# A change to a kernel

A Trainium2 kernel in raw Bass. Each change is traced through the code before it is run; then its result is given, and at the end why.

## The inputs

From the reference program:

~~~python
D_MODEL = 1024
BATCH = 1
SEQ = 1024
DEPTH = 1
DEC_BATCH = 1
DEC_SEQ = 32
PAST_LEN = 1024
CHUNK = 64
N_HEADS = 16
N_KV_HEADS = 4
HEAD_DIM = 64
GROUP = N_HEADS // N_KV_HEADS
WINDOW = 128
N_BACK_CHUNKS = WINDOW // CHUNK
D_ATTN = N_HEADS * HEAD_DIM
D_KV = N_KV_HEADS * HEAD_DIM
D_LRU = D_MODEL
N_LRU_BLOCKS = 16
LRU_BLOCK = D_LRU // N_LRU_BLOCKS
LRU_C = 8.0
LRU_CONV_W = 4
D_FF = 3 * D_MODEL
FFN_CONV_W = 3
N_BRANCH = 2
D_IN = 2 * D_LRU + D_ATTN + 2 * D_KV + N_BRANCH * D_MODEL
IN_SPLITS = [D_LRU, 2 * D_LRU, 2 * D_LRU + D_ATTN, 2 * D_LRU + D_ATTN + D_KV, 2 * D_LRU + D_ATTN + 2 * D_KV]
EPS = 1e-6
NEG = -1e30
kernel_name = "hawk_swa_sink_convffn_stream"
~~~

The reference program's inputs, by name, type and shape:

~~~text
x_prompt: float32 [1, 1024, 1024]
x_sample: float32 [1, 32, 1024]
state_lru_conv: float32 [1, 1, 3, 1024]
state_lru_h: float32 [1, 1, 1024]
cache_k: float32 [1, 1, 128, 4, 64]
cache_v: float32 [1, 1, 128, 4, 64]
state_ffn_conv: float32 [1, 1, 2, 3072]
g_mix: float32 [1, 1024]
w_in: float32 [1, 1024, 5632]
b_gate: float32 [1, 2048]
w_lru_conv: float32 [1, 4, 1024]
b_lru_conv: float32 [1, 1024]
w_lru_a: float32 [1, 16, 64, 64]
b_lru_a: float32 [1, 1024]
w_lru_i: float32 [1, 16, 64, 64]
b_lru_i: float32 [1, 1024]
lru_lambda: float32 [1, 1024]
g_q: float32 [1, 64]
g_k: float32 [1, 64]
attn_sink: float32 [1, 16]
w_br_lru: float32 [1, 1024, 1024]
w_br_attn: float32 [1, 1024, 1024]
w_out: float32 [1, 1024, 1024]
g_ffn: float32 [1, 1024]
w_up: float32 [1, 1024, 6144]
w_ffn_conv: float32 [1, 3, 3072]
b_ffn_conv: float32 [1, 3072]
w_down: float32 [1, 3072, 1024]
~~~

## The kernel

This version passes the check below. Parts that the changes do not touch are left out, as marked.

~~~python
from contextlib import ExitStack
import concourse.bass as bass
import numpy as np
from concourse import mybir
F32 = mybir.dt.float32
F32R = mybir.dt.float32r
ACT = mybir.ActivationFunctionType
ALU = mybir.AluOpType
AXX = mybir.AxisListType.X
P = 128
DM, SEQ, DSEQ, PAD = 1024, 1024, 32, 4
NKV, HD, CHUNK, WIN = 4, 64, 64, 128
DFF = 3 * DM
KT = DM // P
FT = DFF // P
SMP = SEQ + PAD
T = SMP + DSEQ
CHUNKS = [(0, 354), (354, 354), (708, 352)]
NC = SEQ // CHUNK
EPS = 1e-6
LRU_HIST, FFN_HIST = 3, 2
# ... lines 22 to 24 left out
PAIR_B = PAIR_G + KT // 2
PAIR_R = PAIR_B + KT // 2
# ... lines 27 to 33 left out
def out_before(p):
    return 3 * (p if p <= PAIR_V else p - 1)
# ... lines 36 to 38 left out
Y_ACT = dict(R=out_before(PAIR_B))
Y_ACT["G0"] = Y_ACT["R"] + 3 * KT
X_DVE = dict(B=3, G0=3 + 3 * KT // 2)
X_DVE["O"] = X_DVE["G0"] + 3 * (KT - 1)
X_DVE["F"] = X_DVE["O"] + 3 * KT // 2
Y_DVE = dict(B=3, G0=3 + 3 * KT // 2)
# ... lines 45 to 50 stand in the diff
Y_END = Y_DVE["F"] + FFN_PARTS * (UP + DOWN)
VEC = {}
_at = 0
for _name, _n in (("bg_lru", KT), ("bg_att", KT), ("conv_w", 4 * KT), ("conv_b", KT), ("b_a", KT), ("b_i", KT), ("lam", KT),
                  ("g_mix", KT), ("g_ffn", KT), ("fconv_w", 3 * FT), ("fconv_b", FT), ("h0", KT), ("g_q", 1), ("g_k", 1),
                  ("sink_p", 8), ("sink_s", 4), ("conv0", LRU_HIST * KT), ("fconv0", FFN_HIST * FT)):
# ... lines 57 to 59 left out
class Count:
    def __init__(self, sem):
        self.sem, self.n, self.turns = sem, 0, []
# ... lines 63 to 67 left out
        for i, k, _ in self.turns:
# ... lines 69 to 72 left out
    def leave(self, trips):
        _, k, start = self.turns.pop()
        assert self.n - start == k, (self.n - start, k)
        self.n = start + k * trips
def build(nc, xT, W, wab, vecs, mats, kc, vc, yT, o_lconv, o_h, o_fconv, o_kp, o_ks, o_vp, o_vs):
    ctx = ExitStack()
    with ctx:
        def sem(name):
            return ctx.enter_context(nc.semaphore(name))
# ... lines 82 to 92 left out
        FULL = [P, KT, T]
        x_hi, _ = place("x_hi", FULL, F32R)
        x_lo, _ = place("x_lo", FULL, F32R)
# ... lines 96 to 98 left out
        resid = sb("resid", FULL, F32, at_c)
        sqsum = sb("sqsum", FULL, F32, at_d)
        merged = sb("merged", FULL, F32, at_e)
# ... lines 102 to 107 left out
        k_sq = [resid[:, 4, :], resid[:, 5, :]]
        kG = [merged[:, 4, :], merged[:, 7, :]]
        pt = sb("pt", [P, 2, 4 * P], F32, at_e + 6 * T * 4)
        kout = sb("kout", [P, 2, WIN + DSEQ], F32, at_e + (5 * T * 4 + 31) // 32 * 32)
        w_raw, w_hi, w_lo = [], [], []
# ... lines 113 to 119 left out
        ident, ones, bones = mat[:, 0, :], mat[:, 1, :], mat[:, 2, :]
        halfb = sb("halfb", [P, 4 * KT])
        lamc = sb("lamc", [P, 2, KT])
# ... lines 123 to 132 left out
        U = sb("U", [P, LRU_HIST + T], F32, tr)
        base[0] += gates_bytes
        FA = sb("FA", [P, T])
        FI = sb("FI", [P, T])
        FS = sb("FS", [P, T])
        XC = [sb(f"XC{i}", [P, 354]) for i in range(3)]
        wabs = sb("wabs", [P, 2, P])
        at = [tr]
        def ta(name, shape):
            size = 4 * int(np.prod(shape[1:]))
            t = sb(name, shape, F32, at[0])
            at[0] += (size + 31) // 32 * 32
            assert at[0] <= end
            return t
# ... lines 147 to 153 left out
        nrq = ta("nrq", [P, 2, 2, 2 * NC + 2])
        small = [ta(f"small{i}", [P, 6, 4]) for i in range(2)]
        at = [tr]
        GB = ta("GB", [P, FFN_HIST + T])
        GC = [ta(f"GC{i}", [P, 354]) for i in range(3)]
        GV = [ta(f"GV{i}", [P, 354]) for i in range(3)]
        at = [tr]
        nacc = ta("nacc", [P, T])
# ... lines 162 to 167 stand in the diff
        def V(name, i=0, n=1):
            a, _ = VEC[name]
            return vec[:, a + i:a + i + n]
        def VD(name, i, n=1):
            a, _ = VEC[name]
            return vec[:, bass.ds(i + a, n)]
        def row(t, k, c0, cn):
            if isinstance(k, int):
                return t[:, k, c0:c0 + cn]
            return t[:, bass.ds(k, 1), c0:c0 + cn].rearrange("p a n -> p (a n)")
        def cols(c0, n):
            return slice(c0, c0 + n) if isinstance(c0, int) else bass.ds(c0, n)
# ... lines 180 to 183 left out
        s_wab = sem("lru_gate_weights_loaded")
        wx_loaded, wy_loaded = sem("wx_loaded"), sem("wy_loaded")
        wx_ready, wy_ready = sem("wx_ready"), sem("wy_ready")
        w_hi_done = sem("w_hi_done")
        x_done, y_done = sem("x_done"), sem("y_done")
        x_act, y_act = sem("x_freed_by_act"), sem("y_freed_by_act")
        x_dve, y_dve = sem("x_freed_by_dve"), sem("y_freed_by_dve")
        act_c, dve_c = sem("act_chain"), sem("dve_chain")
# ... lines 192 to 206 stand in the diff
            sem(f"ffn_{x}") for x in ("history", "c0", "conv", "gelu", "hi", "lo"))
        s_out = sem("outputs_stored")
        s_own = [sem(f"own_{x}") for x in ("pool", "pe", "act")]
        block = ctx.enter_context(nc.Block())
        NB = NC + 1
# ... lines 212 to 234 left out
        SUMS_BANK, SUMS_COL = (6, 3), (0, 2 * P)
# ... lines 236 to 263 left out
        def _(sp):
            for n, (c0, cn) in enumerate(CHUNKS):
                for h in range(2):
                    kk = slice(h * KT // 2, (h + 1) * KT // 2)
                    sp.dma_start(resid[:, kk, c0:c0 + cn], xT[kk, :, c0:c0 + cn].rearrange("k p n -> p k n")).then_inc(s_x[2 * n + h], 16)
                if n == 1:
                    sp.dma_start(w_raw[1][:, :], W[1]).then_inc(wy_loaded, 16)
                if n == 0:
                    sp.dma_start(mat[:, :, :], mats).then_inc(s_vec, 16)
                    sp.dma_start(vec[:, :], vecs).then_inc(s_vec, 16)
                    sp.dma_start(w_raw[0][:, :], W[0]).then_inc(wx_loaded, 16)
            sp.wait_ge(n_lo, 3 * KT // 2)
            sp.wait_ge(n_lop, 3 * KT // 2)
            sp.dma_start(kcs[:, :, :], kc).then_inc(s_cache, 16)
            sp.dma_start(vcs[:, :], vc).then_inc(s_cache, 16)
            with sp.Fori(0, NPAIR - 1) as i:
                for s, (done, loaded) in enumerate(((x_done, wx_loaded), (y_done, wy_loaded))):
                    sp.wait_ge(done, i * 3 + 3)
                    sp.dma_start(w_raw[s][:, :], W[bass.ds(i * 2 + (2 + s), 1)].rearrange("a p n -> (a p) n")).then_inc(loaded, 16)
            sp.wait_ge(r_lo, START + 3 * KT)
            sp.dma_start(o_lconv, st_lconv[:, :, :, :]).then_inc(s_out, 16)
            sp.dma_start(o_h, st_h[:, :, :]).then_inc(s_out, 16)
            sp.wait_ge(f_lo, 3 * FT)
            sp.dma_start(o_fconv, st_fconv[:, :, :, :]).then_inc(s_out, 16)
            for k in range(KT):
                sp.wait_ge(x_dve if k % 2 == 0 else y_dve, (X_END if k % 2 == 0 else Y_END) - 3 * (KT // 2 - 1 - k // 2))
                sp.dma_start(yT[k], resid[:, k, :]).then_inc(s_out, 16)
            sp.wait_ge(s_out, 16 * (6 + 3 + KT))
        @block.gpsimd
        def _(pool):
            def split(p, slots=(0, 1)):
                for s in slots:
                    loaded, ready = ((wx_loaded, wx_ready), (wy_loaded, wy_ready))[s]
# ... lines 297 to 318 stand in the diff
        def _(pe):
            def chunk(s, n, hi, lo, before=None, to=None, ks=range(KT)):
                cc, cn = CHUNKS[n]
                out = bank[3 * s + n if to is None else to]
                for k in ks:
                    if before is not None:
                        before(k)
                    for j, (w, x) in enumerate(((w_hi, hi), (w_hi, lo), (w_lo, hi))):
                        last = nc.tensor.matmul(out[:, 0:cn], w[s][:, k * P:(k + 1) * P], x[:, k, cc:cc + cn],
                                                start=(k == 0 and j == 0), stop=(k == KT - 1 and j == 2))
                if ks[-1] == KT - 1:
                    last.then_inc(x_done if s == 0 else y_done, 1)
            def tile(s, i, p0, hi, lo, free=None, freed=None, before=None, after=None):
                pe.wait_ge(wx_ready if s == 0 else wy_ready, i + (p0 + 1))
                for n, (c0, cn) in enumerate(CHUNKS):
                    if free is not None:
                        pe.wait_ge(free, freed + (n - 2))
                    chunk(s, n, hi, lo, None if before is None else lambda k: before(n, k))
                    if after is not None:
                        after(n)
            def loop_tiles(p0, trips, hix, lox, hiy, loy, fx, x0, fy, y0):
                with pe.Fori(0, trips) as i:
                    tile(0, i, p0, hix, lox, fx, i * 3 + x0)
                    tile(1, i, p0, hiy, loy, fy, i * 3 + y0)
            def last_row(sem_, value):
                def before(n, k):
                    if k == KT - 1:
# ... lines 346 to 352 stand in the diff
                last.then_inc(n_ps, 1)
            def norm_spread(which, n):
                pe.wait_ge(n_dg, 3 * which + n + 1)
# ... lines 356 to 386 stand in the diff
                pe.wait_ge((x_act, y_act)[a], c + 1)
# ... lines 388 to 398 stand in the diff
                for k in range(4 * s, 4 * s + 4):
                    for j, (w, x) in enumerate(((w_hi, x_hi), (w_hi, x_lo), (w_lo, x_hi))):
                        last = nc.tensor.matmul(to[:, 0:2 * P], x[:, k, t0:t0 + P], w[s][:, (k % 4) * 2 * P:(k % 4 + 1) * 2 * P],
                                                start=(k == 0 and j == 0), stop=(k == KT - 1 and j == 2))
                return last
            def query_sums(a, b):
                for u in range(units_of(b)):
# ... lines 406 to 408 left out
                    last = nc.tensor.matmul(bank[SUMS_BANK[a]][:, at:at + 2], sq, bones[:, 0:P:HD], start=True, stop=True)
                if b == NC:
                    last.then_inc(a_qs, 1)
            def scores(g):
# ... lines 413 to 419 left out
                lo = max(0, b - 2) * CHUNK
                for u in range(units_of(b)):
                    for e in range(2):
                        rows = slice(64 * e, 64 * e + 64)
                        q = queries(q_rows[a], e, b, u)
                        if b == NC:
                            nc.tensor.matmul(bank[4 + e][:, 0:DSEQ], q, kG[a][rows, SMP:T], start=True, stop=True)
                            last = nc.tensor.matmul(bank[4 + e][:, DSEQ:DSEQ + WIN], q, kcs[rows, a, :], start=True, stop=True)
                        else:
                            n = keys_of(b)[1]
                            last = nc.tensor.matmul(bank[4 + e][:, u * 192:u * 192 + n], q, kG[a][rows, lo:lo + n], start=True, stop=True)
                last.then_inc(a_S, 1)
            def transposes(g):
# ... lines 433 to 436 left out
                for i, (c0, kn, _) in enumerate(groups_of(b)):
                    for v in range(2 * units_of(b)):
                        last = nc.tensor.transpose(bank[6 + i][0:kn, v * P:v * P + P], pr_of(b)[:, v, c0:c0 + kn], ident)
                last.then_inc(a_T, 1)
            def product(g):
# ... lines 442 to 447 left out
                for e in range(2):
                    ch = slice(a * P + 64 * e, a * P + 64 * e + 64)
                    for i, (_, kn, m) in enumerate(groups):
                        v = vcs[0:kn, ch] if m is None else vtok[0:kn, m, ch]
                        last = nc.tensor.matmul(bank[3][64 * e:64 * e + 64, 0:n], v, pt[0:kn, i, e * n:e * n + n],
                                                start=(i == 0), stop=(i == len(groups) - 1))
                last.then_inc(a_O, 1)
            def beside(s, p, n, ks):
                if ks[0] == 0:
                    if n == 0:
                        pe.wait_ge(wx_ready if s == 0 else wy_ready, p + 1)
                    if s == 1:
                        pe.wait_ge(x_act, out_before(p) + n + 1)
                    elif p == PAIR_Q1:
                        pe.wait_ge(v_free, 7 + n)
                    else:
                        pe.wait_ge(y_act, out_before(p) + n - 2)
                chunk(s, n, x_hi, x_lo, to=n, ks=ks)
            def fill(work):
# ... lines 467 to 484 stand in the diff
            for tt in range(6):
                pe.wait_ge(*((x_act, out_before(2) + tt + 1) if tt < 3 else (y_act, out_before(2) + tt - 2)))
                v_half(tt, 0)
            pe.wait_ge(wy_ready, PAIR_V + 1)
            for tt in range(3):
# ... lines 490 to 565 left out
            gated(PAIR_G0, "G0", gates_first, gates_later, last_row(r_lo, START + 3 * (KT - 1)))
            pe.wait_ge(m_lo, KT - 1)
            tile(0, 0, PAIR_O, x_hi, x_lo, x_dve, X_DVE["O"], before=last_row(m_lo, KT - 1))
            tile(1, 0, PAIR_O, x_hi, x_lo, y_dve, Y_DVE["O"])
            loop_tiles(PAIR_O + 1, KT // 2 - 2, x_hi, x_lo, x_hi, x_lo, x_dve, X_DVE["O"] + 3, y_dve, Y_DVE["O"] + 3)
            last_o = 3 * (KT // 2 - 1)
# ... lines 572 to 581 stand in the diff
                pair = f * PAIRS_PER_PART + j
                tile(0, pair, PAIR_F, x_hi, x_lo, x_act, f * UP + j * 3 + X_ACT["F"])
                tile(1, pair, PAIR_F, x_hi, x_lo, y_dve, f * (UP + DOWN) + j * 3 + Y_DVE["F"])
            def down(f):
                pe.wait_ge(f_lo, f * (3 * KT) + 3 * (KT - 1))
                pe.wait_ge(x_act, f * UP + (X_ACT["F"] + UP))
                pe.sem_inc(s_own[1], 1)
                with pe.Fori(0, KT // 2) as j:
                    pair = f * PAIRS_PER_PART + j
                    tile(0, pair, PAIR_F + KT, act_hi, act_lo, x_dve, f * DOWN + j * 3 + X_DVE["F"],
                         before=last_row(f_lo, f * (3 * KT) + 3 * (KT - 1)))
# ... lines 593 to 608 stand in the diff
            down(0)
            with pe.Fori(0, FFN_PARTS - 1) as i:
                f = i + 1
                pe.wait_ge(x_dve, f * DOWN + X_DVE["F"])
                pe.sem_inc(s_own[1], 1)
# ... lines 614 to 617 left out
        def _(act):
            A = nc.scalar.activation
            def wait(sem_, value):
                act.wait_ge(sem_, value)
                act.sem_inc(s_own[2], 1)
# ... lines 623 to 625 left out
            def norm_hi(which, n, ks=range(KT)):
                c0, cn = CHUNKS[n]
                for k in ks:
                    act.wait_ge(n_f32, KT * (3 * which + n) + k + 1)
                    A(x_hi[:, k, c0:c0 + cn], ntmp[k][:, 0:cn], ACT.Copy).then_inc(n_hi, 1)
            def squares(n):
                c0, cn = CHUNKS[n]
                for h in range(2):
                    kk = slice(h * KT // 2, (h + 1) * KT // 2)
                    act.wait_ge(s_x[2 * n + h], 16)
                    A(merged[:, kk, c0:c0 + cn], resid[:, kk, c0:c0 + cn], ACT.Square).then_inc(n_sq, 1)
            act.sem_inc(r_tanh, START)
# ... lines 638 to 652 stand in the diff
            A(halfb[:, 2 * KT:4 * KT], V("b_a", 0, 2 * KT), ACT.Copy, scale=0.5)
            def head_out(s, p, n, to, square, b):
                c0, cn = CHUNKS[n]
                act.wait_ge(x_done if s == 0 else y_done, 3 * p + n + 1)
                A(to[:, c0:c0 + cn], bank[b][:, 0:cn], ACT.Copy)
                A(square[:, c0:c0 + cn], bank[b][:, 0:cn], ACT.Square).then_inc(x_act if s == 0 else y_act, 1)
            def key_root(a, c):
                c0, cn = CHUNKS[c]
                m = 3 * a + c
                act.wait_ge(h_ps, m + 1)
                if m > 2:
                    act.wait_ge(h_rdy, m - 2)
                A(irms[:, c0:c0 + cn], bank[6 + m % 2][:, 0:cn], ACT.Sqrt, bias=epsc[:, 0:1], scale=1.0 / HD).then_inc(h_rt, 1)
# ... lines 666 to 672 left out
            def exps(g):
# ... lines 674 to 676 left out
                for v in range(nu):
                    e, u = (v // 2, v % 2) if nu == 4 else (v, 0)
                    A(pr_of(b)[:, v, at:at + keys], bank[4 + e][:, u * 192:u * 192 + keys], ACT.Exp,
                      bias=sm[:, 1, v:v + 1], scale=rq[:, a, e, 2 * b + u:2 * b + u + 1], accum_out=sm[:, 4, v:v + 1])
                act.wait_ge(a_sink, g + 1)
                A(sm[:, 3, 0:nu], sm[:, 2, 0:nu], ACT.Exp).then_inc(a_exp, 1)
            def att_hi(g):
# ... lines 684 to 686 left out
                A(c_hi[:, 4 * a:4 * a + 4, columns(b)], bank[3][:, 0:4 * cn].rearrange("p (t r) -> p r t", r=4),
                  ACT.Copy).then_inc(a_hi, 1)
            def gate_out(s, p, n):
                c0, cn = CHUNKS[n]
                j = GATES[2 * (p - PAIR_G) + s]
# ... lines 692 to 702 stand in the diff
                        r_ = 2 * (p - 1) + s
                        head_out(s, p, n, q_rows[0][:, :, r_], q_sq[0][:, :, r_], 3 * s + n)
            for tt in range(6):
                v_out(tt)
# ... lines 707 to 744 left out
            def first_gate(p0, half0):
                for n, (c0, cn) in enumerate(CHUNKS):
                    act.wait_ge(x_done, 3 * p0 + n + 1)
                    A(GG[n][:, 0:cn], bank[n][:, 0:cn], ACT.Tanh, bias=halfb[:, half0:half0 + 1], scale=0.5).then_inc(x_act, 1)
            def gates(p0, half0, stage):
                with act.Fori(0, KT - 1) as i:
                    for n, (c0, cn) in enumerate(CHUNKS):
                        wait(y_done, i * 3 + (3 * p0 + n + 1))
                        wait(x_dve, i * 3 + (X_DVE[stage] + n + 1))
                        A(GG[n][:, 0:cn], bank[3 + n][:, 0:cn], ACT.Tanh, bias=halfb[:, bass.ds(i + (half0 + 1), 1)],
                          scale=0.5).then_inc(y_act, 1)
# ... lines 756 to 781 stand in the diff
            def lru_gelu(j):
                for n, (c0, cn) in enumerate(CHUNKS):
                    wait(y_done, j * 3 + (3 * PAIR_R + n + 1))
                    A(row(sqsum, j, c0, cn), bank[3 + n][:, 0:cn], ACT.Gelu_apprx_tanh).then_inc(y_act, 1)
            def lru_hi(j):
                for n, (c0, cn) in enumerate(CHUNKS):
                    wait(r_z, j * 3 + (n + 1))
                    A(row(c_hi, j, c0, cn), FA[:, c0:c0 + cn], ACT.Copy).then_inc(r_hi, 1)
            load_wab(0)
# ... lines 791 to 813 stand in the diff
            with act.Fori(0, KT - 1) as k:
                wait(m_mrg, k * 3 + 3)
                A(row(x_hi, k, 0, T), row(merged, k, 0, T), ACT.Copy, scale=0.5).then_inc(m_hi, 1)
            for n, (c0, cn) in enumerate(CHUNKS):
                act.wait_ge(m_mrg, 3 * (KT - 1) + n + 1)
                A(row(x_hi, KT - 1, c0, cn), row(merged, KT - 1, c0, cn), ACT.Copy, scale=0.5).then_inc(m_hi, 1)
# ... lines 820 to 832 left out
            last = KT // 2 - 1
# ... lines 834 to 846 left out
            with act.Fori(0, FFN_PARTS) as f:
                with act.Fori(0, KT) as j:
# ... lines 849 to 855 left out
                    for n, (c0, cn) in enumerate(CHUNKS):
                        wait(y_dve, used + (n - 2))
                        A(GC[n][:, 0:cn], GB[:, FFN_HIST + c0:FFN_HIST + c0 + cn], ACT.Identity,
                          bias=VD("fconv_b", ft), scale=VD("fconv_w", ft * 3 + 2)).then_inc(f_c0, 1)
# ... lines 860 to 866 left out
        def _(dve):
            D = nc.vector
            ch = Count(dve_c)
            def link(ins):
                ch.inc(ins)
                dve.wait_ge(dve_c, ch.value())
            def norm_scale(which, n):
                root, y, m, t = (nst[:, i, 6 * n:6 * n + 6] for i in range(4))
                dve.wait_ge(n_rt, 3 * which + n + 1)
                link(D.reciprocal(y, root))
                D.tensor_scalar(m, bank[n][:, 0:6], -0.5 / DM, -0.5 * EPS, ALU.mult, ALU.add)
                link(D.tensor_tensor(t, y, y, ALU.mult))
                link(D.tensor_tensor(t, t, m, ALU.mult))
                link(D.scalar_tensor_tensor(y, t, 1.5, y, ALU.add, ALU.mult))
                for b in range(3):
                    last = D.tensor_scalar(dg[:, 3 * n + b, :], ident, y[:, 2 * b:2 * b + 1], None, ALU.mult)
                last.then_inc(n_dg, 1)
# ... lines 884 to 889 stand in the diff
                    D.tensor_tensor(x_lo[:, k, c0:c0 + cn], ntmp[k][:, 0:cn], x_hi[:, k, c0:c0 + cn].bitcast(F32),
# ... lines 891 to 914 stand in the diff
                c0, cn = CHUNKS[c]
                ck = slice(c0, c0 + cn)
                dve.wait_ge(h_rt, 3 * a + c + 1)
                link(D.reciprocal(irms[:, ck], irms[:, ck]))
                link(D.scalar_tensor_tensor(kG[a][:, ck], kG[a][:, ck], V("g_k"), irms[:, ck], ALU.mult, ALU.mult))
                if c == 2:
                    D.tensor_copy(kout[:, a, 0:WIN], kG[a][:, SEQ - WIN:SEQ])
                    link(D.tensor_copy(kout[:, a, WIN:WIN + DSEQ], kG[a][:, SMP:T]))
# ... lines 923 to 945 left out
            def normalise(g):
# ... lines 947 to 951 left out
                for v in range(nu):
                    last = D.tensor_scalar(pr_of(b)[:, v, at:at + keys], pr_of(b)[:, v, at:at + keys], sm[:, 5, v:v + 1], None, ALU.mult)
# ... lines 954 to 1032 left out
            def lru_history(j):
                dve.wait_ge(x_act, j * 3 + (X_ACT["R"] + 3))
                for r, c0 in enumerate((SEQ, T)):
                    D.tensor_copy(st_lconv[:, cols(j, 1), r, :].rearrange("p a n -> p (a n)"), U[:, c0:c0 + LRU_HIST])
                D.tensor_copy(U[:, SMP:SMP + LRU_HIST], VD("conv0", j * LRU_HIST, LRU_HIST)).then_inc(r_fix, 1)
            def lru_conv(j, n):
                c0, cn = CHUNKS[n]
                dve.wait_ge(r_x0, j * 3 + (n + 1))
                for tap in (2, 1, 0):
                    ins = D.scalar_tensor_tensor(XC[n][:, 0:cn], U[:, tap + c0:tap + c0 + cn], VD("conv_w", j * 4 + tap),
                                                 XC[n][:, 0:cn], ALU.mult, ALU.add)
# ... lines 1044 to 1056 stand in the diff
                D.tensor_tensor_scan(FI[:, 0:SEQ], FA[:, 0:SEQ], FI[:, 0:SEQ], 0.0, ALU.mult, ALU.add)
                D.memset(FI[:, SEQ:SMP], 0.0)
                D.tensor_tensor_scan(FI[:, SMP:T], FA[:, SMP:T], FI[:, SMP:T], VD("h0", j), ALU.mult, ALU.add).then_inc(r_h, 1)
                dve.wait_ge(r_h, j + 1)
                for r, c0 in enumerate((SEQ - 1, T - 1)):
                    D.tensor_copy(st_h[:, cols(j, 1), r:r + 1].rearrange("p a n -> p (a n)"), FI[:, c0:c0 + 1])
                for n, (c0, cn) in enumerate(CHUNKS):
                    dve.wait_ge(y_act, j * 3 + (Y_ACT["R"] + n + 1))
                    D.tensor_tensor(FA[:, c0:c0 + cn], FI[:, c0:c0 + cn], row(sqsum, j, c0, cn), ALU.mult).then_inc(r_z, 1)
            def lru_lo(j):
                for n, (c0, cn) in enumerate(CHUNKS):
                    dve.wait_ge(r_hi, j * 3 + (n + 1))
                    D.tensor_tensor(row(d_lo, j, c0, cn), FA[:, c0:c0 + cn], row(c_hi, j, c0, cn).bitcast(F32),
                                    ALU.subtract).then_inc(r_lo, 1)
            lru_history(0)
            for n in range(3):
                lru_conv(0, n)
# ... lines 1074 to 1087 stand in the diff
                c0, cn = CHUNKS[n]
                D.scalar_tensor_tensor(GV[n][:, 0:cn], GG[n][:, 0:cn], 1.0, banks[n][:, 0:cn], ALU.add, ALU.mult).then_inc(freed, 1)
                dve.wait_ge(freed, Y_DVE["G0"] + n + 1 if freed is y_dve else j * 3 + (X_DVE["G0"] + n + 1))
                D.tensor_tensor(row(merged, j, c0, cn), row(merged, j, c0, cn), GV[n][:, 0:cn], ALU.add).then_inc(m_mrg, 1)
            joins(PAIR_G0, "G0", join_lru)
# ... lines 1093 to 1129 left out
            with dve.Fori(0, FFN_PARTS) as f:
                ch.enter(f, 3 * KT)
                with dve.Fori(0, KT) as j:
# ... lines 1133 to 1139 left out
                    for n, (c0, cn) in enumerate(CHUNKS):
                        dve.wait_ge(f_c0, ft * 3 + (n + 1))
                        for tap in (1, 0):
                            ins = D.scalar_tensor_tensor(GC[n][:, 0:cn], GB[:, tap + c0:tap + c0 + cn], VD("fconv_w", ft * 3 + tap),
# ... lines 1144 to 1175 left out
    rows = cat([np.arange(HD) + HD * h for h in order])
# ... lines 1177 to 1247 left out
~~~

## The check

Each version is built for the chip and then run in the instruction-level simulator with its race detector on. The run must end, and the outputs must be finite and agree with the reference within bounds. A version can fail by a data race, a semaphore race, a deadlock, NaN or inf, wrong values, a read of memory that it has not written, or a refusal by the build. The simulator fills memory that was never written with NaN and refuses most reads of bytes that still belong to an earlier tile.

## Change 1, to the kernel above

~~~diff
--- before.py
+++ after.py
@@ -45,6 +45,10 @@
 Y_DVE["O"] = Y_DVE["G0"] + 3
 Y_DVE["F"] = Y_DVE["O"] + 3 * KT // 2
 START = 4
+POOL_ROWS = [(3, 5, 7), (1, 3, 5, 7), (1, 3, 5, 7), (), (1, 3, 5, 7), (1, 3, 5, 7)]
+def lo_done(m, k):
+    on_pool = k in POOL_ROWS[m]
+    return on_pool, sum((j in POOL_ROWS[i]) == on_pool for i in range(m + 1) for j in range(KT) if i < m or j <= k)
 NORM_BLOCKS = [(n, min(P * b, cn - P)) for n, (_, cn) in enumerate(CHUNKS) for b in range(3)]
 UP, DOWN = 3 * KT, 3 * KT // 2
 X_END = X_DVE["F"] + FFN_PARTS * DOWN
@@ -162,6 +166,7 @@
         nst = ta("nst", [P, 4, 2 * len(NORM_BLOCKS)])
         dg = ta("dg", [P, len(NORM_BLOCKS), P])
         ntmp = [ta(f"ntmp{i}", [P, 354]) for i in range(KT)]
+        zeros = ta("zeros", [P, 512])
         bankpair = [ctx.enter_context(nc.psum_tensor(f"banks{b}", [P, 2, 512], F32)) for b in range(4)]
         bank = [bankpair[b // 2][:, b % 2, :] for b in range(8)]
         XB, YB = bank[0:3], bank[3:6]
@@ -192,15 +197,16 @@
         s_eps, s_exp_lam, s_lamc = sem("eps_set"), sem("exp_lambda"), sem("lambda_ready")
         n_sq, n_acc, n_ps, n_rt, n_dg, n_bc, n_f32, n_hi, n_lo = (
             sem(f"norm_{x}") for x in ("squares", "summed", "psum", "root", "diagonals", "broadcast", "f32", "hi", "lo"))
-        n_lop, s_zero = sem("norm_lo_by_pool"), sem("zeros_set")
+        n_lop, n_accp, s_zero = sem("norm_lo_by_pool"), sem("norm_summed_by_pool"), sem("zeros_set")
+        n_part = sem("norm_partial_sums")
         h_ps, h_rt, h_rdy = (sem(f"heads_norm_{x}") for x in ("psum", "root", "ready"))
         a_sink = sem("att_sink_less_top")
         v_done, v_free = sem("v_done"), sem("v_freed")
         a_kc, a_qs, a_qrt, a_S, a_stat, a_exp, a_nrm, a_T, a_ev, a_O, a_hi, a_lo = (
             sem(f"att_{x}") for x in ("cached_k_scaled", "q_sums", "q_roots", "scores", "stats", "exp", "normalised", "transposed",
                                       "p_copied", "out", "hi", "lo"))
-        r_fix, r_x0, r_xc, r_ps, r_tanh, r_sqa, r_om, r_root, r_h, r_z, r_hi, r_lo = (
-            sem(f"lru_{x}") for x in ("history", "x0", "xc", "psum", "tanh", "a_squared", "one_minus_a2", "root", "h",
+        r_fix, r_x0, r_xc, r_ps, r_tanh, r_in, r_sqa, r_om, r_root, r_h, r_z, r_hi, r_lo = (
+            sem(f"lru_{x}") for x in ("history", "x0", "xc", "psum", "tanh", "inputs", "a_squared", "one_minus_a2", "root", "h",
                                       "z", "hi", "lo"))
         m_mrg, m_hi, m_lo = sem("merged"), sem("merged_hi"), sem("merged_lo")
         f_fix, f_c0, f_conv, f_gelu, f_hi, f_lo = (
@@ -297,22 +303,46 @@
                     pool.wait_ge(loaded, p * 16 + 16)
                     if not isinstance(p, int):
                         pool.sem_inc(s_own[0], 1)
-                    nc.gpsimd.tensor_scalar(w_hi[s][:, :], w_raw[s][:, :], 1.0, 0.0, ALU.mult, ALU.add).then_inc(w_hi_done, 1)
-                    pool.wait_ge(w_hi_done, p * 2 + (s + 1))
-                    nc.gpsimd.tensor_tensor(w_lo[s][:, :], w_raw[s][:, :], w_hi[s][:, :].bitcast(F32), ALU.subtract).then_inc(ready, 1)
-            def norm(which):
-                for n, (c0, cn) in enumerate(CHUNKS):
-                    for k in range(1, KT, 2):
-                        pool.wait_ge(n_hi, KT * (3 * which + n) + k + 1)
-                        nc.gpsimd.tensor_tensor(x_lo[:, k, c0:c0 + cn], ntmp[k][:, 0:cn],
-                                                x_hi[:, k, c0:c0 + cn].bitcast(F32), ALU.subtract).then_inc(n_lop, 1)
-            nc.gpsimd.memset(nacc[:, 0:512], 0.0).then_inc(s_zero, 1)
+                    quarters = [slice(q * DM // 4, (q + 1) * DM // 4) for q in range(4)]
+                    for q in quarters:
+                        nc.gpsimd.tensor_scalar(w_hi[s][:, q], w_raw[s][:, q], 1.0, 0.0, ALU.mult, ALU.add).then_inc(w_hi_done, 1)
+                    pool.wait_ge(w_hi_done, p * 8 + 4 * (s + 1))
+                    for q in quarters:
+                        last = nc.gpsimd.tensor_tensor(w_lo[s][:, q], w_raw[s][:, q], w_hi[s][:, q].bitcast(F32), ALU.subtract)
+                    last.then_inc(ready, 1)
+            def norm_lo(which, n, k):
+                c0, cn = CHUNKS[n]
+                pool.wait_ge(n_hi, KT * (3 * which + n) + k + 1)
+                nc.gpsimd.tensor_tensor(x_lo[:, k, c0:c0 + cn], ntmp[k][:, 0:cn],
+                                        x_hi[:, k, c0:c0 + cn].bitcast(F32), ALU.subtract).then_inc(n_lop, 1)
+            def x_sums():
+                c0, cn = CHUNKS[2]
+                ck, part = slice(c0, c0 + cn), 0
+                pool.wait_ge(n_sq, 6)
+                for half in (4, 2, 1):
+                    for k in range(half):
+                        if half == 4 and k < len(POOL_ROWS[0]):
+                            norm_lo(0, 0, POOL_ROWS[0][k])
+                        if half == 1:
+                            pool.wait_ge(n_part, 6)
+                            nc.gpsimd.tensor_tensor(nacc[:, ck], merged[:, 0, ck], merged[:, 1, ck], ALU.add).then_inc(n_accp, 1)
+                        else:
+                            if half == 2:
+                                pool.wait_ge(n_part, 4)
+                            nc.gpsimd.tensor_tensor(merged[:, k, ck], merged[:, k, ck], merged[:, k + half, ck], ALU.add).then_inc(n_part, 1)
+            nc.gpsimd.memset(zeros[:, :], 0.0).then_inc(s_zero, 1)
+            pool.wait_ge(n_acc, START + 2)
             split(0)
-            norm(0)
+            x_sums()
+            for n in (1, 2):
+                for k in POOL_ROWS[n]:
+                    norm_lo(0, n, k)
             with pool.Fori(0, PAIR_F - 1) as i:
                 split(i + 1)
             split(PAIR_F)
-            norm(1)
+            for n in (1, 2):
+                for k in POOL_ROWS[3 + n]:
+                    norm_lo(1, n, k)
             with pool.Fori(0, NPAIR - PAIR_F - 1) as i:
                 split(i + (PAIR_F + 1))
         @block.tensor
@@ -346,7 +376,6 @@
                         pe.wait_ge(sem_, value + (n + 1))
                 return before
             def norm_sums(which, n):
-                pe.wait_ge(n_acc, START + 3 * KT + n + 1)
                 for b, (_, off) in enumerate(NORM_BLOCKS[3 * n:3 * n + 3]):
                     c0 = CHUNKS[n][0] + off
                     last = nc.tensor.matmul(bank[n][:, 2 * b:2 * b + 2], nacc[:, c0:c0 + P], ones[:, 0:2], start=True, stop=True)
@@ -356,31 +385,25 @@
                 for b, (_, off) in enumerate(NORM_BLOCKS[3 * n:3 * n + 3]):
                     last = nc.tensor.matmul(bank[6 + n % 2][:, off:off + P], ones, dg[:, 3 * n + b, :], start=True, stop=True)
                 last.then_inc(n_bc, 1)
-            def normed(which, n):
+            def normed(which, n, ahead=0):
                 def before(k):
-                    done, each = (n_lo, n_lop)[k % 2], KT // 2 * (3 * which + n) + k // 2 + 1
-                    pe.wait_ge(done, each)
+                    for j in range(k, k + ahead + 1) if k == 0 else (k + ahead,) if k + ahead < KT else ():
+                        on_pool, done = lo_done(3 * which + n, j)
+                        pe.wait_ge(n_lop if on_pool else n_lo, done)
                 return before
-            def square_sums(n):
-                for h in range(2):
-                    pe.wait_ge(n_sq, 2 * n + h + 1)
-                    for k in range(h * KT // 2, (h + 1) * KT // 2):
-                        for b, (_, off) in enumerate(NORM_BLOCKS[3 * n:3 * n + 3]):
-                            c0 = CHUNKS[n][0] + off
-                            last = nc.tensor.matmul(bank[n][:, 2 * b:2 * b + 2], merged[:, k, c0:c0 + P], ones[:, 0:2],
-                                                    start=(k == 0 and b == 0), stop=(k == KT - 1 and b == 2))
-                last.then_inc(n_ps, 1)
             def warm_up(n):
                 for _ in range(n):
-                    nc.tensor.matmul(bank[7][:, 0:512], nacc[:, 0:P], nacc[:, 0:512], start=True, stop=True)
+                    nc.tensor.matmul(bank[7][:, 0:512], zeros[:, 0:P], zeros[:, :], start=True, stop=True)
             pe.wait_ge(s_zero, 1)
-            warm_up(6)
+            warm_up(7)
             pe.wait_ge(s_vec, 32)
-            square_sums(0)
+            pe.wait_ge(n_acc, START + 2)
+            norm_sums(0, 0)
             warm_up(2)
             norm_spread(0, 0)
-            square_sums(1)
             warm_up(1)
+            pe.wait_ge(n_acc, START + 3)
+            norm_sums(0, 1)
             def key_sum(a, c):
                 c0, cn = CHUNKS[c]
                 m = 3 * a + c
@@ -388,11 +411,6 @@
                 if m > 1:
                     pe.wait_ge(h_rt, m - 1)
                 nc.tensor.matmul(bank[6 + m % 2][:, 0:cn], bones, k_sq[a][:, c0:c0 + cn], start=True, stop=True).then_inc(h_ps, 1)
-            def key_sums(a):
-                def before(n, k):
-                    for c in ((0, 1) if (n, k) == (0, 0) else (2,) if (n, k) == (0, KT // 2) else ()):
-                        key_sum(a, c)
-                return before
             def v_half(tt, s):
                 t0 = tt * P if tt < SEQ // P else T - P
                 to = bank[tt % 6]
@@ -467,18 +485,21 @@
                 for (s, p, n), ks in work:
                     beside(s, p, n, ks)
             pe.wait_ge(wx_ready, 1)
-            chunk(0, 0, x_hi, x_lo, normed(0, 0))
+            chunk(0, 0, x_hi, x_lo, normed(0, 0, 2))
             norm_spread(0, 1)
             pe.wait_ge(wy_ready, 1)
             chunk(1, 0, x_hi, x_lo)
-            square_sums(2)
-            chunk(0, 1, x_hi, x_lo, normed(0, 1))
+            chunk(0, 1, x_hi, x_lo, normed(0, 1, 2))
+            pe.wait_ge(n_accp, 1)
+            norm_sums(0, 2)
+            chunk(1, 1, x_hi, x_lo)
             norm_spread(0, 2)
-            chunk(1, 1, x_hi, x_lo)
-            chunk(0, 2, x_hi, x_lo, normed(0, 2))
+            chunk(0, 2, x_hi, x_lo, normed(0, 2, 2))
             chunk(1, 2, x_hi, x_lo)
-            tile(0, 0, 1, x_hi, x_lo, x_act, out_before(1), before=key_sums(0))
-            tile(1, 0, 1, x_hi, x_lo, y_act, out_before(1), before=key_sums(1))
+            for a, c in ((0, 0), (0, 1), (0, 2), (1, 0), (1, 1)):
+                key_sum(a, c)
+            tile(0, 0, 1, x_hi, x_lo, x_act, out_before(1), before=lambda n, k: key_sum(1, 2) if (n, k) == (0, 0) else None)
+            tile(1, 0, 1, x_hi, x_lo, y_act, out_before(1))
             tile(0, 0, 2, x_hi, x_lo, x_act, out_before(2))
             tile(1, 0, 2, x_hi, x_lo, y_act, out_before(2))
             pe.wait_ge(wx_ready, PAIR_V + 1)
@@ -572,10 +593,12 @@
             tile(0, 0, PAIR_F - 1, x_hi, x_lo, x_dve, X_DVE["O"] + last_o)
             def norm_begins(n, k):
                 if (n, k) == (1, KT - 3):
+                    pe.wait_ge(n_acc, START + 3 * KT + 1)
                     norm_sums(1, 0)
                 elif (n, k) == (2, 3):
                     norm_spread(1, 0)
                 elif (n, k) == (2, KT - 1):
+                    pe.wait_ge(n_acc, START + 3 * KT + 2)
                     norm_sums(1, 1)
             tile(1, 0, PAIR_F - 1, x_hi, x_lo, y_dve, Y_DVE["O"] + last_o, before=norm_begins)
             def up(f, j):
@@ -593,16 +616,17 @@
                     tile(1, pair, PAIR_F + KT, act_hi, act_lo, y_dve, f * (UP + DOWN) + j * 3 + (Y_DVE["F"] + UP))
             pe.wait_ge(x_dve, X_DVE["F"])
             pe.wait_ge(wx_ready, PAIR_F + 1)
-            chunk(0, 0, x_hi, x_lo, normed(1, 0))
+            chunk(0, 0, x_hi, x_lo, normed(1, 0, 2))
+            pe.wait_ge(n_acc, START + 3 * KT + 3)
             norm_sums(1, 2)
             norm_spread(1, 1)
             pe.wait_ge(wy_ready, PAIR_F + 1)
             pe.wait_ge(y_dve, Y_DVE["F"])
             chunk(1, 0, x_hi, x_lo)
-            chunk(0, 1, x_hi, x_lo, normed(1, 1))
+            chunk(0, 1, x_hi, x_lo, normed(1, 1, 2))
             norm_spread(1, 2)
             chunk(1, 1, x_hi, x_lo)
-            chunk(0, 2, x_hi, x_lo, normed(1, 2))
+            chunk(0, 2, x_hi, x_lo, normed(1, 2, 2))
             chunk(1, 2, x_hi, x_lo)
             with pe.Fori(0, KT - 1) as j:
                 up(0, j + 1)
@@ -638,15 +662,14 @@
             act.wait_ge(s_eps, 1)
             A(warm[:, :], epsc[:, 0:1], ACT.Sqrt)
             squares(0)
+            squares(1)
             norm_root(0, 0)
-            squares(1)
+            squares(2)
             norm_hi(0, 0, range(0, 2))
             norm_root(0, 1)
             norm_hi(0, 0, range(2, KT))
-            squares(2)
-            norm_hi(0, 1, range(0, 4))
+            norm_hi(0, 1)
             norm_root(0, 2)
-            norm_hi(0, 1, range(4, KT))
             norm_hi(0, 2)
             act.wait_ge(s_vec, 32)
             A(halfb[:, 0:2 * KT], V("bg_lru", 0, 2 * KT), ACT.Copy, scale=0.5)
@@ -692,11 +715,12 @@
                 act.wait_ge(x_done if s == 0 else y_done, 3 * p + n + 1)
                 A(merged[:, j, c0:c0 + cn], bank[n][:, 0:cn], ACT.Tanh, bias=halfb[:, KT + j:KT + j + 1],
                   scale=0.5).then_inc(x_act if s == 0 else y_act, 1)
-            for s, n in ((0, 0), (1, 0), (0, 1), (1, 1), (0, 2), (1, 2)):
+            for s, n in ((0, 0), (1, 0), (0, 1), (1, 1), (0, 2)):
                 head_out(s, 0, n, kG[s], k_sq[s], 3 * s + n)
-            for a in range(2):
-                for c in range(3):
-                    key_root(a, c)
+            for a, c in ((0, 0), (0, 1), (0, 2), (1, 0), (1, 1)):
+                key_root(a, c)
+            head_out(1, 0, 2, kG[1], k_sq[1], 5)
+            key_root(1, 2)
             for p in (1, 2):
                 for s in range(2):
                     for n in range(3):
@@ -756,26 +780,25 @@
             def load_wab(j):
                 src = wab[j] if isinstance(j, int) else wab[bass.ds(j, 1)].rearrange("a p m n -> (a p) m n")
                 act.dma_start(wabs[:, :, :], src).then_inc(s_wab, 16)
-            def lru_u(j):
-                for n, (c0, cn) in enumerate(CHUNKS):
-                    wait(x_done, j * 3 + (3 * PAIR_R + n + 1))
-                    A(U[:, LRU_HIST + c0:LRU_HIST + c0 + cn], bank[n][:, 0:cn], ACT.Copy).then_inc(x_act, 1)
-            def lru_x0(j):
-                wait(r_fix, j + 1)
-                for n, (c0, cn) in enumerate(CHUNKS):
-                    A(XC[n][:, 0:cn], U[:, LRU_HIST + c0:LRU_HIST + c0 + cn], ACT.Identity,
-                      bias=VD("conv_b", j), scale=VD("conv_w", j * 4 + 3)).then_inc(r_x0, 1)
-            def lru_decay(j):
-                for n, (c0, cn) in enumerate(CHUNKS):
-                    ck = slice(c0, c0 + cn)
-                    wait(r_ps, j * 3 + (n + 1))
-                    A(FA[:, ck], bank[6][:, 0:cn], ACT.Tanh, bias=halfb[:, cols(j + 2 * KT, 1)], scale=0.5)
-                    A(FI[:, ck], bank[7][:, 0:cn], ACT.Tanh, bias=halfb[:, cols(j + 3 * KT, 1)], scale=0.5).then_inc(r_tanh, 1)
-                    wait(r_tanh, j * 3 + (START + n + 1))
-                    A(row(resid, j, c0, cn), FA[:, ck], ACT.Tanh, bias=lamc[:, 0, cols(j, 1)], scale=lamc[:, 0, cols(j, 1)])
-                    A(FA[:, ck], FA[:, ck], ACT.Exp, bias=lamc[:, 1, cols(j, 1)], scale=lamc[:, 1, cols(j, 1)]).then_inc(act_c, 1)
-                    wait(act_c, j * 3 + (n + 2))
-                    A(FS[:, ck], FA[:, ck], ACT.Square).then_inc(r_sqa, 1)
+            def lru_u(j, n):
+                c0, cn = CHUNKS[n]
+                wait(x_done, j * 3 + (3 * PAIR_R + n + 1))
+                A(U[:, LRU_HIST + c0:LRU_HIST + c0 + cn], bank[n][:, 0:cn], ACT.Copy).then_inc(x_act, 1)
+            def lru_x0(j, n):
+                c0, cn = CHUNKS[n]
+                A(XC[n][:, 0:cn], U[:, LRU_HIST + c0:LRU_HIST + c0 + cn], ACT.Identity,
+                  bias=VD("conv_b", j), scale=VD("conv_w", j * 4 + 3)).then_inc(r_x0, 1)
+            def lru_decay(j, n):
+                c0, cn = CHUNKS[n]
+                ck = slice(c0, c0 + cn)
+                wait(r_ps, j * 3 + (n + 1))
+                A(FA[:, ck], bank[6][:, 0:cn], ACT.Tanh, bias=halfb[:, cols(j + 2 * KT, 1)], scale=0.5)
+                A(FI[:, ck], bank[7][:, 0:cn], ACT.Tanh, bias=halfb[:, cols(j + 3 * KT, 1)], scale=0.5).then_inc(r_tanh, 1)
+                wait(r_tanh, j * 3 + (START + n + 1))
+                A(row(resid, j, c0, cn), FA[:, ck], ACT.Tanh, bias=lamc[:, 0, cols(j, 1)], scale=lamc[:, 0, cols(j, 1)])
+                A(FA[:, ck], FA[:, ck], ACT.Exp, bias=lamc[:, 1, cols(j, 1)], scale=lamc[:, 1, cols(j, 1)]).then_inc(act_c, 1)
+                wait(act_c, j * 3 + (n + 2))
+                A(FS[:, ck], FA[:, ck], ACT.Square).then_inc(r_sqa, 1)
             def lru_root(j):
                 act.wait_ge(r_om, j * 3 + 3)
                 A(FS[:, :], FS[:, :], ACT.Sqrt, scale=0.25).then_inc(r_root, 1)
@@ -791,23 +814,35 @@
             act.wait_ge(y_dve, Y_DVE["G0"])
             act.wait_ge(s_out, 16 * 6)
             act.wait_ge(s_lamc, 1)
-            lru_u(0)
-            lru_x0(0)
+            for n in range(3):
+                lru_u(0, n)
+            act.wait_ge(r_fix, 1)
+            for n in range(3):
+                lru_x0(0, n)
             lru_gelu(0)
             with act.Fori(0, KT - 1) as j:
+                wait(r_xc, j * 3 + 2)
+                lru_u(j + 1, 0)
                 wait(r_xc, j * 3 + 3)
-                lru_u(j + 1)
+                lru_u(j + 1, 1)
+                lru_u(j + 1, 2)
                 wait(r_lo, j * 3 + START)
-                lru_decay(j)
+                for n in range(3):
+                    lru_decay(j, n)
+                    if n < 2:
+                        wait(r_in, j * 3 + (n + 1))
+                        wait(r_fix, j + 2)
+                        lru_x0(j + 1, n)
                 load_wab(j + 1)
                 lru_root(j)
-                lru_x0(j + 1)
+                lru_x0(j + 1, 2)
                 lru_gelu(j + 1)
                 lru_hi(j)
             act.wait_ge(r_xc, 3 * KT)
             first_gate(PAIR_G0, 0)
             act.wait_ge(r_lo, START + 3 * (KT - 1))
-            lru_decay(KT - 1)
+            for n in range(3):
+                lru_decay(KT - 1, n)
             lru_root(KT - 1)
             lru_hi(KT - 1)
             gates(PAIR_G0, 0, "G0")
@@ -884,6 +919,7 @@
             def norm_rows(which, n, between=None):
                 (c0, cn), g = CHUNKS[n], "g_ffn" if which else "g_mix"
                 m = 3 * which + n
+                rows = [k for k in range(KT) if k not in POOL_ROWS[m]]
                 dve.wait_ge(n_bc, m + 1)
                 def lo(k):
                     dve.wait_ge(n_hi, KT * m + k + 1)
@@ -891,24 +927,39 @@
                                     ALU.subtract).then_inc(n_lo, 1)
                 for k in range(KT):
                     if m:
-                        dve.wait_ge((n_lo, n_lop)[k % 2], KT // 2 * (m - 1) + k // 2 + 1)
+                        on_pool, done = lo_done(m - 1, k)
+                        dve.wait_ge(n_lop if on_pool else n_lo, done)
                     D.scalar_tensor_tensor(ntmp[k][:, 0:cn], resid[:, k, c0:c0 + cn], V(g, k),
                                            bank[6 + n % 2][:, 0:cn], ALU.mult, ALU.mult).then_inc(n_f32, 1)
-                    if k in (2, 4, 6):
+                    if k - 2 in rows:
                         lo(k - 2)
                     if k == KT // 2 and between is not None:
                         between()
-                lo(KT - 2)
+                for k in (KT - 2, KT - 1):
+                    if k in rows:
+                        lo(k)
             dve.sem_inc(x_dve, 3)
             dve.sem_inc(y_dve, 3)
-            dve.sem_inc(n_acc, START + 3)
+            dve.sem_inc(n_acc, START + 1)
             dve.sem_inc(r_lo, START)
             D.memset(epsc[:, 0:1], EPS)
             D.memset(epsc[:, 1:2], HD * EPS).then_inc(s_eps, 1)
             dve.wait_ge(s_vec, 32)
+            def x_sums(n):
+                c0, cn = CHUNKS[n]
+                ck = slice(c0, c0 + cn)
+                for h in range(2):
+                    r = h * KT // 2
+                    dve.wait_ge(n_sq, 2 * n + h + 1)
+                    link(D.tensor_tensor(merged[:, r:r + 2, ck], merged[:, r:r + 2, ck], merged[:, r + 2:r + 4, ck], ALU.add))
+                    link(D.tensor_tensor(merged[:, r, ck], merged[:, r, ck], merged[:, r + 1, ck], ALU.add))
+                D.tensor_tensor(nacc[:, ck], merged[:, 0, ck], merged[:, KT // 2, ck], ALU.add).then_inc(n_acc, 1)
+            x_sums(0)
             norm_scale(0, 0)
+            x_sums(1)
             norm_rows(0, 0, lambda: norm_scale(0, 1))
-            norm_rows(0, 1, lambda: norm_scale(0, 2))
+            norm_rows(0, 1)
+            norm_scale(0, 2)
             norm_rows(0, 2)
             link(D.tensor_scalar(negsink[:, :], V("sink_p", 0, 12), -1.0, None, ALU.mult))
             def key_norm(a, c):
@@ -1044,13 +1095,13 @@
                     if tap:
                         link(ins)
                 ins.then_inc(r_xc, 1)
-            def lru_inputs(j):
-                for n, (c0, cn) in enumerate(CHUNKS):
-                    ck = slice(c0, c0 + cn)
-                    dve.wait_ge(r_tanh, j * 3 + (START + n + 1))
-                    D.scalar_tensor_tensor(FI[:, ck], FI[:, ck], 1.0, XC[n][:, 0:cn], ALU.add, ALU.mult)
-                    dve.wait_ge(r_sqa, j * 3 + (n + 1))
-                    D.scalar_tensor_tensor(FS[:, ck], FS[:, ck], 1.0, row(resid, j, c0, cn), ALU.add, ALU.mult).then_inc(r_om, 1)
+            def lru_inputs(j, n):
+                c0, cn = CHUNKS[n]
+                ck = slice(c0, c0 + cn)
+                dve.wait_ge(r_tanh, j * 3 + (START + n + 1))
+                D.scalar_tensor_tensor(FI[:, ck], FI[:, ck], 1.0, XC[n][:, 0:cn], ALU.add, ALU.mult).then_inc(r_in, 1)
+                dve.wait_ge(r_sqa, j * 3 + (n + 1))
+                D.scalar_tensor_tensor(FS[:, ck], FS[:, ck], 1.0, row(resid, j, c0, cn), ALU.add, ALU.mult).then_inc(r_om, 1)
             def lru_scan(j):
                 dve.wait_ge(r_root, j + 1)
                 link(D.tensor_tensor(FI[:, :], FI[:, :], FS[:, :], ALU.mult))
@@ -1074,14 +1125,16 @@
             with dve.Fori(0, KT - 1) as j:
                 ch.enter(j, 2 * 3 + 1)
                 lru_history(j + 1)
-                lru_inputs(j)
+                for n in range(3):
+                    lru_inputs(j, n)
+                    if n < 2:
+                        lru_conv(j + 1, n)
                 lru_scan(j)
-                lru_conv(j + 1, 0)
+                lru_conv(j + 1, 2)
                 lru_lo(j)
-                lru_conv(j + 1, 1)
-                lru_conv(j + 1, 2)
                 ch.leave(KT - 1)
-            lru_inputs(KT - 1)
+            for n in range(3):
+                lru_inputs(KT - 1, n)
             lru_scan(KT - 1)
             lru_lo(KT - 1)
             def join_lru(j, n, banks, freed):
~~~

### Trace

1. Hunks in order.
   - `POOL_ROWS` and `lo_done` split the norm's low rows between `n_lop` and `n_lo`.
   - `zeros` [128,512] is a new SBUF scratch.
   - New semaphores are `n_accp`, `n_part` and `r_in`.
   - Pool: `split` works in quarters, with `w_hi_done` waits at `p*8+4*(s+1)`. `norm` gives way to `norm_lo` and `x_sums`, which touch `merged`, `nacc` and `x_lo`.
   - PE: `norm_sums` loses its inner wait, `square_sums` goes, `warm_up` reads `zeros`, and `normed` takes `ahead`. The order of chunks, sums and key sums changes (banks 0 to 7).
   - ACT: squares and roots are reordered, the last head output moves, and `lru_u`, `lru_x0` and `lru_decay` become per chunk.
   - DVE: `norm_rows` follows `POOL_ROWS`, `x_sums(n)` is new, `n_acc` is seeded with START+1, and the LRU loop is interleaved per chunk (`U`, `XC`, `FI`, `FS`).

2. `lo_done`. For m=0 Pool has rows 3, 5, 7 and DVE has 0, 1, 2, 4, 6. For m=1 and m=2 each has four. `lo_done(0,7)` gives Pool 3, `lo_done(1,1)` gives Pool 4, and `lo_done(2,7)` gives Pool 3+4+4 = 11. On the DVE side `lo_done(2,6)` gives 5+4+4 = 13. For m=3 Pool has none, and for m=4 and 5 four each, so `n_lop` ends at 19. In `norm_rows(0,0)`, `lo(k-2)` runs for 0, 1, 2, 4 and the tail runs 6, five increments in ascending order. The new function is consistent with its producers.

3. Do Pool's increments really number 11 in the first norm? In `x_sums`, `norm_lo` runs only when `half == 4 and k < len(POOL_ROWS[0])`, so k=0, 1, 2 give rows 3, 5, 7: `n_lop` = 3. Then `for n in (1, 2): for k in POOL_ROWS[n]` adds 8, making 11. Pool next enters `Fori(0, PAIR_F - 1)` with `split(i + 1)`, and only after `split(PAIR_F)` comes another `norm_lo`.

4. Who else waits on `n_lop`? PE's `normed` and DVE's `norm_rows` use `lo_done`. The SP stream still holds `sp.wait_ge(n_lo, 3 * KT // 2)` and `sp.wait_ge(n_lop, 3 * KT // 2)`, that is 12 and 12. No hunk touches these lines. In the old code Pool took rows 1, 3, 5, 7 of three chunks, exactly 12. Now `n_lo` reaches 13 and meets its wait, while `n_lop` stands at 11.

5. Can anything supply the twelfth increment while SP waits? The only printed increment of `n_lop` is in `norm_lo`, and the DVE seeds cover only `x_dve`, `y_dve`, `n_acc` and `r_lo`. The twelfth is `norm_lo(1, 1, 1)` on Pool, after `split(PAIR_F)`. `split(1)` needs `pool.wait_ge(loaded, 1*16+16)` = 32 on `wx_loaded`. SP has issued `W[0]` and `W[1]` only, so `wx_loaded` is 16. The DMAs for `W[2]` onward stand in the SP loop behind the blocked wait. SP waits for Pool and Pool waits for SP: a closed cycle. PE then blocks at `tile(0, 0, 1, ...)` on `wx_ready` 2. The cached keys and values sit behind the same wait.

6. Could the run stop earlier on the way there? ACT issues `squares(0)`, then `squares(1)`, then root 0. DVE `x_sums(0)` waits `n_sq` 1 and 2, links each fold, writes `nacc` and moves `n_acc` from START+1 to START+2. PE waits for that before `norm_sums(0, 0)`. Pool's wait for START+2 is met by the same increment. `x_sums(1)` gives START+3, matching PE. In `x_sums` on Pool, four adds bring `n_part` to 4 and two bring it to 6, each waited for before the next fold. `n_accp` 1 then guards `nacc` chunk 2 for PE. No cycle lies here: Pool's `norm_lo(0,0,3)` needs `n_hi` 4, which ACT gives without chunk 2's sum.

7. PSUM in the new PE order. `norm_sums(0, 1)` writes bank 1, and `norm_spread(0, 1)` awaits `n_dg` 2, so DVE's read of bank 1 in `norm_scale` precedes `chunk(0, 1)`. `norm_sums(0, 2)` uses bank 2, `chunk(1, 1)` uses bank 4, and `norm_spread(0, 2)` uses bank 6 after `n_dg` 3, which follows DVE's rows of chunk 0. `warm_up` uses bank 7 before spread 1. `zeros` is set whole by memset, and PE waits `s_zero` before reading it. These places close. Its 2048 bytes fall under `assert at[0] <= end`, whose limit is in omitted lines, so no total can be formed.

8. Quarter splits: each slot adds four to `w_hi_done`, so pair p ends at 8p+4 and 8p+8, equal to the wait. Each quarter keeps its partitions and columns. This closes.

9. LRU part, briefly. `lru_u(j+1, 0)` writes `U[3:357]` after `r_xc` 3j+2. `lru_conv(j, 1)` reads from column 354 and is done by then, and chunk 2 starts at 708. `lru_x0(j+1, n)` overwrites `XC[n]` after `r_in` 3j+n+1, and `lru_decay` has already waited `r_ps` for that chunk; the PE gate lines are omitted. `r_fix` j+2 follows `x_act` for all three `lru_u` copies, ordering ACT's own read of `U`. Chain count: 3 convs × 2 links + 1 in the scan = 7, as `ch.enter(j, 2 * 3 + 1)` states. No printed fault.

10. Weighing. The risky-looking reordering of PSUM and `U` closes on its waits. What remains is the SP wait for 12 on a semaphore that stops at 11 until later weights arrive, and SP itself must load those weights. This holds on every schedule, in the first pair of the kernel. No race was found before that point, so the expected failure is a hang after pair 0, with SP, Pool and PE all waiting.

Verdict before the run: it deadlocks (chance of passing: 2 in 100).

### Result

The version deadlocked.

~~~text
DeadlockException: Deadlock detected!
simulate(): machine quiescent with 17 timeline(s) still parked — deadlock:
  core 0 I-132: parked on SemWait { wait: SyncWait { sync_type: semaphore, id: 136, ant_name: Some("norm_lo_by_pool"), wait_mode: sem_ge_imm, wait_value: Some(12), wait_reg: None }, receive_overhead_ns: 0 }
  core 0 I-254: parked on SemWait { wait: SyncWait { sync_type: semaphore, id: 111, ant_name: Some("wx_loaded"), wait_mode: sem_ge_reg, wait_value: None, wait_reg: Some("Pool_tmp_251") }, receive_overhead_ns: 8 }
  core 0 I-5644: parked on SemWait { wait: SyncWait { sync_type: semaphore, id: 140, ant_name: Some("heads_norm_psum"), wait_mode: sem_ge_imm, wait_value: Some(6), wait_reg: None }, receive_overhead_ns: 4 }
  core 0 I-583: parked on SemWait { wait: SyncWait { sync_type: semaphore, id: 113, ant_name: Some("wx_ready"), wait_mode: sem_ge_imm, wait_value: Some(2), wait_reg: None }, receive_overhead_ns: 12 }
  core 0 I-6901: parked on SemWait { wait: SyncWait { sync_type: semaphore, id: 141, ant_name: Some("heads_norm_root"), wait_mode: sem_ge_imm, wait_value: Some(6), wait_reg: None }, receive_overhead_ns: 7 }
[cut]
~~~

## Trying a fix

Steps 4 and 5 found this fault: I-132 is SP's `norm_lo_by_pool` wait for 12 against 11 increments; I-254 (Pool, `wx_loaded`) and I-583 (PE, `wx_ready` 2) wait behind it. The neighbouring `n_lo` wait for 12 must become 13, or the last DVE row goes uncovered.

~~~diff
--- before.py
+++ after.py
@@ -279,6 +279,7 @@
                     sp.dma_start(vec[:, :], vecs).then_inc(s_vec, 16)
                     sp.dma_start(w_raw[0][:, :], W[0]).then_inc(wx_loaded, 16)
-            sp.wait_ge(n_lo, 3 * KT // 2)
-            sp.wait_ge(n_lop, 3 * KT // 2)
+            for k in (KT - 2, KT - 1):
+                on_pool, done = lo_done(2, k)
+                sp.wait_ge(n_lop if on_pool else n_lo, done)
             sp.dma_start(kcs[:, :, :], kc).then_inc(s_cache, 16)
             sp.dma_start(vcs[:, :], vc).then_inc(s_cache, 16)
~~~

`lo_done(2, 6)` gives `n_lo` 13 and `lo_done(2, 7)` gives `n_lop` 11, exactly the first norm's low rows, and neither producer needs `W[2]`. SP can then load the caches and later weights. The hang hid everything after pair 0: the per-chunk LRU loop, the second norm and left-out gate lines. Their printed waits and counts agree, so a second fault is possible but less likely than a pass. Chance of passing: 83 in 100.

The patched version passed the check.

The run confirms that with waits for 13 and 11 the hang is gone and that no second fault lay behind it in the simulator; by the code, the step from 12 to 11 on `n_lop` ends the hang, since `n_lo` already met its old wait; the patched version was not run on a chip. The patch cures the fault and adds no order beyond the 24 low rows that SP awaited before change 1. Nothing of the change is given up, and no other printed wait needs mending. Raising `n_lo` to 13 was not tested alone, so its need rests on the code. A wait for 12 would leave row 6 of chunk 2 uncounted, but which bytes `kcs` and `vcs` share with the norm's tiles stands in left-out lines, so the printed code does not show that this would be a race.

## Why change 1 failed

The rule comes from the code: the count that a wait asks for must be reachable without work that lies behind that wait, and a pair of waits that stands for "all rows done" must follow the split of those rows. Before the change each engine made 12 low rows, so `3 * KT // 2` was exact on both semaphores. A chip would hang too (not run). The Trainium skill's page "Debugging Trainium Hangs" names unsatisfiable semaphore waits as a cause.

The trace in hindsight. The forecast was right, by the real cause. Steps 3 to 5 decided it, and they hold. Step 7 left the space total open because `end` is not printed; the build reached simulation, so that doubt is settled. Step 9 left out the PE gate lines, and the stopped run says nothing of the LRU part; the patch touches none of it, and the patched version passes.

To carry over. When a change moves work between two engines that count on separate semaphores, recount every wait on both, including those in streams the diff leaves untouched, and see whether the missing increment lies behind the waiter itself.
